# A change to a kernel

A Trainium2 kernel in Tile. Each change is traced through the code before it is run; then its result is given, and at the end why.

## The inputs

From the reference program:

~~~python
D_MODEL = 1024
BATCH = 1
SEQ = 512
DEPTH = 2
SSM_GROUP = 16
N_GROUPS = D_MODEL // SSM_GROUP
SSM_STATE = 64
N_HEADS = 16
HEAD_DIM = D_MODEL // N_HEADS
ATTN_DIM = N_HEADS * HEAD_DIM
D_FF = 4 * D_MODEL
Q_BLOCK = 128
N_A_LAYERS = DEPTH // 2
N_B_LAYERS = DEPTH - N_A_LAYERS
RMS_EPS = 1e-6
DT_MIN = 1e-3
DT_MAX = 1e-1
DEPTH_2 = 1
MEM_LEN = 256
DIFF_HEADS = 8
DIFF_HEAD_DIM = 64
DIFF_V_DIM = 2 * DIFF_HEAD_DIM
DIFF_QK_WIDTH = DIFF_HEADS * 2 * DIFF_HEAD_DIM
DIFF_WIDTH = DIFF_HEADS * DIFF_V_DIM
CONV_WIDTH = D_MODEL
CONV_K = 3
MEM_HEADS = 4
MEM_HEAD_DIM = 256
MEM_WIDTH = MEM_HEADS * MEM_HEAD_DIM
N_BRANCH = 3
D_FF_2 = 4 * D_MODEL
NORM_EPS = 1e-6
MASK_VALUE = -1e30
SPLIT_SIZES = (DIFF_QK_WIDTH, DIFF_QK_WIDTH, DIFF_WIDTH, 3 * CONV_WIDTH, MEM_WIDTH, N_BRANCH * D_MODEL)
SPLIT_POINTS = tuple(int(v) for v in np.cumsum(SPLIT_SIZES)[:-1])
PROJ_WIDTH = int(sum(SPLIT_SIZES))
_drawn_inputs = setup_inputs
def setup_inputs(seed=0):
    out = dict(first_inputs(seed))
    for name, value in second_inputs(seed + 1).items():
        if name != "x":
            out[name + "_2"] = value
    return out
def setup_inputs(seed=0):
    import zlib
    import numpy as np
    out = dict(_drawn_inputs(seed))
    spreads = {}
    factors = {'ssm_a_re': 64.0,
     'norm_mem_g_2': 8.0,
     'q_norm_g_2': 6.577,
     'k_norm_g_2': 6.163,
     'lam_k1_2': 2.997,
     'lam_q2_2': 24.141,
     'lam_k2_2': 64.0,
     'subln_g_2': 11.855,
     'mq_norm_g_2': 8.0,
     'mk_norm_g_2': 8.0,
     'norm_mlp_g_2': 3.802}
    for name, (base, spread) in spreads.items():
        noise = np.random.default_rng([zlib.crc32(name.encode()), seed]).standard_normal(out[name].shape)
        drawn = base * np.exp(spread * noise) if base else spread * noise
        out[name] = __import__('jax').numpy.asarray(drawn.astype(out[name].dtype))
    for name, factor in factors.items():
        out[name] = (out[name] * factor).astype(out[name].dtype)
    return out
~~~

## The kernel

This version passes the check below. Parts that the changes do not touch are left out, as marked.

~~~python
import math
from contextlib import ExitStack
import numpy as np
import concourse.bass as bass
import concourse.tile as tile
from concourse import mybir
F32 = mybir.dt.float32
F32R = mybir.dt.float32r
I32 = mybir.dt.int32
AF = mybir.ActivationFunctionType
ALU = mybir.AluOpType
AX = mybir.AxisListType
P = 128
S = 512
D = 1024
M = 256
EPS = 1e-6
NEG = -1e30
MAGIC = 12582912.0
# ... lines 20 to 25 stand in the diff
NT = (1, 2, 3, 5, 7)
# ... lines 27 to 33 stand in the diff
DF = (1,)
WL = (1, 1)
FILL = (9, 0, 2, 0, 1, 1, 0, 0, 2, 3, 0, 1, 1, 0, 1, 1, 0, 0, 0, 0, 2, 0, 1, 1, 0, 0, 0, 0, 0, 1, 0, 0, 2, 0, 1, 1, 0, 0, 1, 0, 0, 0, 0, 0, 6, 0, 2, 2, 0, 2, 6, 5, 1, 3)
MULT, ADD, SUB, MAX, MIN = ALU.mult, ALU.add, ALU.subtract, ALU.max, ALU.min
C_MSK, C_SH, C_SF, C_LT, C_HM, C_END = 0, 128, 176, 224, 230, 246
GAINS = ("mlp0", "mlp1", "kv", "mix1", "fin", "mix2", "mlp2", "mem")
G_OFF = {n: 8 * i for i, n in enumerate(GAINS)}
O_QN, O_KN, O_SUB, O_MQ, O_MK, O_BG, O_CW, O_BF, O_END = 64, 65, 66, 67, 69, 71, 95, 119, 120
def const_pack():
    c = np.zeros((P, C_END), np.float32)
    r = np.arange(P)
    c[:, C_MSK:C_MSK + 128] = np.where(r[None, :] > r[:, None], NEG, 0.0)
# ... lines 46 to 66 left out
def layout(**a):
# ... lines 68 to 74 left out
    o["xT"] = c(x.T.reshape(8, P, S).transpose(1, 0, 2))
    o["xU"] = c(x.reshape(64, 8, 64, 16)[:, ::-1].transpose(1, 3, 2, 0).reshape(P, 64, 64))
    o["memT"] = c(f("mem_2")[0].T.reshape(8, P, M).transpose(1, 0, 2))
    def pair(v):
        return v.reshape((32, 2, 64) + v.shape[2:]).transpose(
            (1, 2, 0) + tuple(range(3, 1 + v.ndim))).reshape((P, 32) + v.shape[2:])
    pa = np.empty((P, 3, 32), np.float32)
    pa[:, 0] = pair(np.broadcast_to(f("ssm_log_dt")[0][:, None], (64, 64)))
    pa[:, 1] = pair(f("ssm_a_re")[0])
    pa[:, 2] = pair(f("ssm_a_im")[0])
    o["spA"] = pa
    o["spB"] = np.stack([pair(f("ssm_b_re")[0]), pair(f("ssm_b_im")[0])], axis=1)
    o["spC"] = np.stack([pair(f("ssm_c_re")[0].transpose(0, 2, 1)),
                         pair(f("ssm_c_im")[0].transpose(0, 2, 1))], axis=1)
# ... lines 89 to 96 left out
    for n, v in zip(GAINS, (f("mlp_norm")[0], f("mlp_norm")[1], f("kv_norm"), f("mix_norm")[1], f("final_norm"),
# ... lines 98 to 111 left out
    def stat(w):
        kk, n = w.shape
        return c(w.reshape(kk // D, 8, P, n // P, P).transpose(3, 0, 2, 1, 4))
    def mov(w):
        return c(w.reshape(4, 2, P, 2, S).transpose(3, 0, 2, 1, 4))
    wg = f("ssm_w_glu")[0].reshape(4, 8, 2, 16, 2 * D).transpose(0, 2, 1, 3, 4).reshape(D, 2 * D)
    o["glu"] = stat(wg)
    for l in range(2):
        o[f"w1_{l}"] = stat(f("mlp_w1")[l])
        o[f"w2_{l}"] = stat(f("mlp_w2")[l])
# ... lines 122 to 125 left out
    o["wv"] = mov(kvf[:, D:2 * D])
# ... lines 127 to 140 left out
class Ctx:
    def __init__(self, nc, tc, a):
        self.nc, self.tc, self.a = nc, tc, a
        self.es, self.pe_ = ExitStack(), ExitStack()
        self.cp = self.pool(self.es, "cp", 1)
        self.wp = self.pool(self.es, "wp", 2)
        self.sm = self.pool(self.es, "sm", 2)
        self.zp = self.pool(self.es, "zp", 16)
        self.pm = self.pool(self.es, "pm", 2, space=bass.MemoryType.PSUM)
        self.tp = self.pa = None
        self.due = []
        self.rest = nc.vector
        self.n = 0
    def pool(self, es, n, b, **k):
        return es.enter_context(self.tc.tile_pool(name=n, bufs=b, **k))
    def close(self):
        self.pe_.close()
        self.es.close()
    def nm(self, s):
# ... lines 160 to 166 stand in the diff
        return self.zp.tile([P, S], dt, tag="z", name=self.nm(s))
    def ps(self, s="ps"):
        return self.pa.tile([P, S], F32, tag="at", name=self.nm(s))
    def psum(self, bufs, banks=0):
        self.pe_.close()
        self.pa = self.pool(self.pe_, "pa", bufs, space=bass.MemoryType.PSUM, reuse_waits="tile")
        if banks:
            t = [self.pa.tile([P, S], F32, tag=f"bank{i}", name=self.nm("bank"), bufs=1) for i in range(5)]
            self.bank = [(t[2 * i], t[2 * i + 1], t[4][:, 256 * i:256 * i + 256]) for i in range(2)]
    def acc(self, s="acc"):
        return self.pm.tile([P, S], F32, tag="acc", name=self.nm(s))
    def macc(self, s="macc"):
        return self.pq.tile([P, S], F32, tag="mem", name=self.nm(s))
# ... lines 180 to 190 left out
    def load_more(self):
        nc = self.nc
        nc.sync.dma_start(self.cst, self.a["cst"])
        nc.scalar.copy(self.ident_r, self.ident)
        nc.scalar.copy(self.mask_r, self.cst[:, C_MSK:C_MSK + 128])
        nc.scalar.copy(self.sel, self.cst[:, C_SH:C_LT])
    def gain(self, n):
        return self.pc[:, G_OFF[n]:G_OFF[n] + 8]
# ... lines 199 to 211 left out
    def rsqrt(self, out, ms, pool, shape):
        y = pool.tile(shape, F32, name=self.nm("rq_y"), tag=f"rq_y{shape[1]}")
        p = pool.tile(shape, F32, name=self.nm("rq_p"), tag=f"rq_p{shape[1]}")
        self.newton(out, ms, y, p)
    def exp(self, out, x, pool, shape):
        v = self.nc.vector
        w = shape[1]
        mk = lambda n, dt=F32: pool.tile(shape, dt, name=self.nm(n), tag=f"{n}{w}")
        k, r, acc, xc, sc = mk("ek"), mk("er"), mk("ea"), mk("ex"), mk("es", I32)
        v.tensor_scalar(xc, x, -87.0, 88.0, MAX, MIN)
# ... lines 222 to 226 left out
        for f in (720, 120, 24, 6, 2, 1):
            v.scalar_tensor_tensor(acc, acc, 1.0 / f, r, ADD, MULT)
        v.tensor_scalar(sc, k, 127.0, 8388608.0, ADD, MULT)
        v.scalar_tensor_tensor(out, acc, 1.0, sc.bitcast(F32), ADD, MULT)
    def hilo(self, src, hi, lo):
        self.nc.scalar.copy(hi, src)
        self.nc.vector.tensor_tensor(lo, src, hi.bitcast(F32), SUB)
    def raw(self, ap):
        w = self.wp.tile([P, 8, 128], F32, tag="wraw", name=self.nm("wraw"), bufs=4)
        self.nc.sync.dma_start(w.rearrange("p a b -> p (a b)"), ap.rearrange("p a b -> p (a b)"))
        return w
    def plan(self):
# ... lines 239 to 245 stand in the diff
        v("wv", 0, "kv")
        o.append(("wf", (0, 0), "kv"))
        v("wv", 1, "kv")
        for m in range(8):
            o.append(("wk", (m, 0), "kv"))
            o.append(("wq", (m, 0), "mix1"))
        o.extend(("wo", (m, 0), None) for m in range(8))
        mlp(1)
        v("wvd", 0, None)
        v("wvd", 1, None)
        win = lambda m: o.append(("win", (m, 0), None))
# ... lines 257 to 261 left out
        o.extend(("wao", (m, 0), None) for m in range(8))
        for n in range(24):
            win((24, 40, 32)[n % 3] + n // 3)
        for br, w in ((2, "wmo"), (1, "wco")):
            for m in range(8):
                win(56 + 8 * br + m)
                o.append((w, (m, 0), None))
        o.extend(("woo", (m, 0), None) for m in range(8))
        mlp(2)
        self.order, self.used, self.now, self.ready, self.steps, self.at = o, 0, 0, {}, [], []
        t = 0
# ... lines 273 to 285 stand in the diff
        if gain is not None:
            sh = list(ap.shape)
            o = sh[1] * idx[1]
            f = w.rearrange("p a b -> p (a b)").rearrange("p (a b) -> p a b", a=sh[1])
            g = self.gain(gain)[:, o:o + sh[1]] if sh[1] < 8 else self.gain(gain)
# ... lines 291 to 298 stand in the diff
    def narrow(self, w, e):
        hi, lo = (self.t(n, F32R).rearrange("p (a b) -> p a b", b=128) for n in ("nhi", "nlo"))
        self.nc.scalar.copy(hi, w)
        e.tensor_tensor(lo, w, hi.bitcast(F32), SUB)
        return hi, lo
    def combine(self, i, name, idx):
# ... lines 305 to 316 stand in the diff
            g_.tensor_tensor(q(B[0], 1), q(B[0], 0), q(B[0], 1), ADD)
        def s2():
            r["s1"] = self.narrow(q(B[0], 1), g_)
# ... lines 320 to 326 stand in the diff
        def s6():
            r["s3"], r["s2"] = cut(self.wide(B[0], v))
        def s7():
            r["s4"] = self.narrow(q(A[0], 1), v)
        return s0, s1, s2, s3, s4, s5, s6, s7
    def supply(self, t):
        self.now = max(self.now, t)
        while self.steps and self.steps[-1][0] <= self.now:
            self.steps.pop()[2]()
    def weights(self, key):
        assert self.order[self.used] == key, (self.order[self.used], key)
        self.supply(self.at[self.used])
        self.used += 1
        return self.ready.pop(self.used - 1) if key[2] != PAIR else self.ready[self.used - 1]
    def later(self, n, fn):
        self.due.append([n, fn])
    def tick(self):
        now = []
        for d in self.due:
            d[0] -= 1
            if d[0] <= 0:
                now.append(d)
        self.due = [d for d in self.due if d[0] > 0]
        for d in now:
            d[1]()
    def flush(self):
        while self.due:
            self.tick()
    def group(self, name, idx, xs, fold=None, p=None):
        p, run = self.begin(name, idx, xs, fold, p)
        run(0, 8 * len(idx))
        return p
    def begin(self, name, idx, xs, fold=None, p=None):
        pe = self.nc.tensor
        self.tick()
        p = self.acc() if p is None else p
        last = 8 * len(idx) - 1
        w = {}
        def run(k0, k1):
            for i in range(k0, k1):
                if i // 8 not in w:
                    w[i // 8] = self.weights((name, idx[i // 8], fold))
                hi, lo = w[i // 8]
                k = i % 8
                if k and k % 2 == 0:
                    self.supply(self.now + 1)
                xh, xl = xs[0][i], xs[1][i]
                pe.matmul(p, hi[:, k], xh, start=i == 0, stop=False)
                pe.matmul(p, hi[:, k], xl, start=False, stop=False)
                pe.matmul(p, lo[:, k], xh, start=False, stop=i == last)
        return p, run
    def tokens(self, name, xs, half, fold=None, each=None):
        pe = self.nc.tensor
        acc = [self.ps("acv") for _ in range(4)]
        for kp in range(4):
            self.tick()
            hi, lo = self.weights((name, (half, kp), fold))
            wv = [w.rearrange("p a b -> p (a b)") for w in (hi, lo)]
            for kk in range(2):
                k = 2 * kp + kk
                wh, wl = (w[:, 512 * kk:512 * kk + 512] for w in wv)
                for t in range(4):
                    tk = slice(128 * t, 128 * t + 128)
                    xh, xl = xs[0][k][:, tk], xs[1][k][:, tk]
                    pe.matmul(acc[t], xh, wh, start=k == 0, stop=False)
                    pe.matmul(acc[t], xh, wl, start=False, stop=False)
                    pe.matmul(acc[t], xl, wh, start=False, stop=k == 7)
            if each is not None:
                each(kp)
        return acc
    def split(self, h, g=None, sums=()):
        v, s_ = self.nc.vector, self.nc.scalar
        hi, lo = [], []
        acc = [self.u("ssum") for _ in sums]
        sq = [self.u("sq") for _ in range(4)] if sums else None
        for m in range(8):
            a, b = self.x("xh"), self.x("xl")
            if g is None:
                self.hilo(h[m], a, b)
# ... lines 406 to 408 left out
            hi.append(a)
            lo.append(b)
            for i, (f, e) in enumerate(sums):
                q = sq[(len(sums) * m + i) % 4] if m else acc[i]
                s_.activation(q, h[m], AF.Square, scale=1.0 if f is None else f[:, m:m + 1])
                if m:
                    e.tensor_tensor(acc[i], acc[i], q, ADD)
        return (hi, lo), acc
    def halves(self, x, e):
        hi, lo = self.t("sh", F32R), self.t("sl", F32R)
        self.nc.scalar.copy(hi, x)
        e.tensor_tensor(lo, x, hi.bitcast(F32), SUB)
        return hi, lo
    def colsum(self, acc):
        p = self.ps("csum")
        for t in range(4):
            for i, x in enumerate(acc):
# ... lines 426 to 428 left out
    def allsum(self, acc):
        p = self.ps("rbp")
        for i, x in enumerate(acc):
            self.nc.tensor.matmul(p, self.ones_r, x, start=i == 0, stop=i == 1)
        return p
    def small(self, n, w=4):
        return self.sm.tile([P, w], F32, tag=f"{n}{w}", name=self.nm(n))
    def diag(self, col):
        v = self.nc.vector
        dg, r = [], self.sm.tile([P, 2, 4], F32R, name=self.nm("dgc"), tag="dgc")
# ... lines 439 to 445 left out
    def bcast(self, dg, name="rb"):
        p = self.allsum(dg)
        rb = self.t(name)
        self.nc.scalar.copy(rb, p)
# ... lines 450 to 455 left out
    def glu(self, x, zs):
        v, s_ = self.nc.vector, self.nc.scalar
        for m in range(8):
            early = self.ps if m < 2 else self.acc
            pg = self.group("glu", [(8 + m, 0)], zs, p=early())
            th = self.t("th")
            s_.activation(th, pg, AF.Tanh, scale=0.5)
            pv = self.group("glu", [(m, 0)], zs, p=early())
# ... lines 464 to 466 left out
    def mlp(self, h, n, out=None):
        v, s_, g_, pe = self.nc.vector, self.nc.scalar, self.nc.gpsimd, self.nc.tensor
        xs, (sq,) = self.split(h, self.gain(f"mlp{n}"), ((None, EM and g_ or v),))
        R = {}
        L, H = slice(0, 256), slice(256, 512)
        def n0():
            R["q"] = self.halves(sq, g_)
        def n1():
            R["d"] = self.diag(self.rcol(self.colsum(R["q"])))
        def n2():
            R["b"] = self.bcast(R["d"])
            while pend:
                hidden(*pend.pop(0))
# ... lines 480 to 571 stand in the diff
        out = [Y[:, 0:128], Z, Y[:, 128:512], X]
        for qb in (1, 3, 0, 2):
            L = 128 * (qb + 1)
            for i, (l, r) in enumerate(pairs):
                pe.matmul(out[qb], l[:, 128 * qb:128 * qb + 128], r[:, 0:L], start=i == 0, stop=False,
                          skip_group_check=True)
            pe.matmul(out[qb][:, L - 128:L], self.ident_r, self.mask_r, start=False, stop=True,
                      skip_group_check=True)
        return out
    def softmax(self, sc, scale=None):
        v, s_ = self.nc.vector, self.nc.scalar
        X, Y, Z = (self.t(n) for n in ("px", "py", "pz"))
        o = [Y[:, 0:128], Z[:, 0:256], Y[:, 128:512], X]
        nm, su, rs = self.small("nm"), self.small("su"), self.small("rs")
        nm2 = nm if scale is None else self.small("nm2")
        for qs in ((1,), (3, 0, 2)) if scale is not None else ((1,), (3,), (0,), (2,)):
            for qb in qs:
                v.tensor_reduce(nm[:, qb:qb + 1], sc[qb], AX.X, MAX, negate=True)
            if scale is not None:
                c = slice(1, 2) if len(qs) == 1 else slice(0, 4)
                v.tensor_tensor(nm2[:, c], nm[:, c], scale[:, c], MULT)
            for qb in qs:
                c = slice(qb, qb + 1)
# ... lines 595 to 598 left out
    def transposed(self, pr, s, z=None):
        pe = self.nc.tensor
        X, Y, Z = self.bank[s]
        Z = Z if z is None else z
        o = [X, Y[:, 0:384], Z, Y[:, 384:512]]
# ... lines 604 to 607 left out
        hl = []
        for p, w in ((X, 512), (Y, 512), (Z, 256)):
            a, b = (self.t(n, F32R)[:, :w] for n in ("ph", "pl"))
            self.hilo(p, a, b)
            hl.append((a, b))
        return [hl[0], tuple(x[:, 0:384] for x in hl[1]), hl[2], tuple(x[:, 384:512] for x in hl[1])]
    def pv(self, o, pt, vh, vl):
        pe = self.nc.tensor
        for kb in range(4):
            ah, al = pt[kb]
            d = o[:, 128 * kb:512]
            pe.matmul(d, vh[kb], ah, start=kb == 0, stop=False, skip_group_check=True)
            pe.matmul(d, vh[kb], al, start=False, stop=False, skip_group_check=True)
            pe.matmul(d, vl[kb], ah, start=False, stop=kb == 3, skip_group_check=True)
    def normed(self, h, rb, g=None):
        v, xs = self.nc.vector, ([], [])
        def each(kp):
            for m in (2 * kp, 2 * kp + 1):
                n = self.u("xn")
# ... lines 627 to 632 left out
                self.hilo(n, x, y)
                xs[0].append(x)
                xs[1].append(y)
        return xs, each
    def token_parts(self, acc, rc):
        v, s_ = self.nc.vector, self.nc.scalar
# ... lines 639 to 646 left out
    def head_parts(self, acc, rc):
        v, s_ = self.nc.vector, self.nc.scalar
        out = []
        for t in range(4):
            out.append([])
            for i in range(2):
                w = self.t("vhl", F32R)
                hi, lo = (w.rearrange("p (h x d) -> p h x d", x=2, d=64)[:, :, x] for x in range(2))
                src = acc[t][:, 256 * i:256 * i + 256].rearrange("p (h d) -> p h d", d=64)
                s_.activation(hi, src, AF.Copy, scale=rc[:, t:t + 1])
                v.scalar_tensor_tensor(lo, src, rc[:, t:t + 1], hi.bitcast(F32), MULT, SUB)
                out[t].append(w)
        return out
    def pv2(self, o, pt, vs):
        pe = self.nc.tensor
        for kb in range(4):
            ah, al = pt[kb]
            c = slice(128 * kb, 512)
            pe.matmul(o[:, c], vs[kb], ah, start=kb == 0, stop=False, skip_group_check=True)
            pe.matmul(o[0:64, c], vs[kb][:, 0:64], al, start=False, stop=kb == 3, skip_group_check=True)
    def fox(self, h):
        nc, v, s_, g_, pe = self.nc, self.nc.vector, self.nc.scalar, self.nc.gpsimd, self.nc.tensor
        a = self.a
        xs, (sq,) = self.split(h, None, ((None, v),))
        c = self.cst
        lt = lambda i: c[:, C_LT + i:C_LT + i + 1]
        N = {}
        hd = self.dp.tile([8, P, S], F32, name="hd")
        def n0():
            N["q"] = self.halves(sq, v)
# ... lines 677 to 683 left out
        for i, f in zip(NF, (n0, n1, n2)):
            self.later(i, f)
        acc = self.tokens("wv", xs, 0, "kv")
        rc = N["c"]
        vs = [self.head_parts(acc, rc)]
        p = self.group("wf", [(0, 0)], xs, "kv")
        rb = N["b"]
        xn, each = self.normed(h, lambda: rb)
# ... lines 692 to 695 left out
        s_.activation(f1, f1, AF.Exp, scale=-1.0)
        s_.activation(f1, f1, AF.Ln, bias=self.ones[:, 0:1])
        v.scalar_tensor_tensor(f1, f0, 0.0, f1, MIN, SUB)
        v.tensor_tensor_scan(f0, self.ones[:, 0:1].to_broadcast([P, S]), f1, 0.0, MULT, ADD)
        fh = self.t("fh", F32R)
        s_.copy(fh, f0)
        v.tensor_tensor(f1, f0, fh.bitcast(F32), SUB)
        L, R = self.t("L"), self.t("R")
        v.tensor_scalar(L, fh.bitcast(F32), lt(0), lt(2), MULT, ADD)
        v.scalar_tensor_tensor(L, f1, lt(1), L, MULT, ADD)
        v.tensor_scalar(R, fh.bitcast(F32), lt(3), lt(5), MULT, ADD)
        v.scalar_tensor_tensor(R, f1, lt(4), R, MULT, ADD)
        ha, hb = slice(0, 64), slice(64, 128)
        qb_, kb_ = [], []
        for i in range(2):
            qa, qb = self.t("qa", F32R), self.t("qb", F32R)
            s_.copy(qa[hb], L[hb])
            s_.copy(qb[ha], L[ha])
            qb_.append((qa, qb))
            kb_.append((self.t("ka", F32R), self.t("kb", F32R)))
        vs.append(self.head_parts(self.tokens("wv", xs, 1, "kv", each), rc))
        kq = {}
        def keys(m):
            ka, kb = kb_[m % 2]
            p, run = self.begin("wk", [(m, 0)], xn, "kv")
            run(0, 4)
            yield
            run(4, 8)
            k0, k1 = self.u("k0", F32R), self.u("k1", F32R)
            for t, src, dst in ((k0, ha, hb), (k1, hb, ha)):
                s_.copy(t[src], p[src])
                s_.copy(t[dst], p[src])
            v.tensor_tensor(ka[ha], p[ha], k0[ha].bitcast(F32), SUB)
            v.tensor_tensor(kb[hb], p[hb], k1[hb].bitcast(F32), SUB)
            g_.tensor_scalar(ka[hb], R[hb], c[hb, C_HM + 2 * m:C_HM + 2 * m + 1], None, MULT)
# ... lines 731 to 746 left out
        oh, ol, part = [], [], []
# ... lines 748 to 762 left out
        more = fillers()
# ... lines 764 to 773 left out
        self.rest = WL[0]and g_ or v
        with self.tc.manual_schedule(engines={mybir.EngineType.PE}):
            sf = head(0)
            for n in range(16):
# ... lines 778 to 789 left out
                pv, lo = self.ps("pv"), self.t("olo")
# ... lines 791 to 794 left out
                if i:
                    a1, b1 = self.t("oh", F32R), self.t("ol", F32R)
# ... lines 797 to 809 left out
        self.rest = v
# ... lines 811 to 813 left out
    def square_parts(self, z, fast=False):
        g_ = self.nc.gpsimd
        q, hi, lo = self.t("sq"), self.t("qh", F32R), self.t("ql", F32R)
# ... lines 817 to 823 left out
    def rms(self, qs, half, width, put, back=True, when=WH):
# ... lines 825 to 827 left out
        R = {}
# ... lines 829 to 865 left out
    def ssm(self, es):
        nc, tc, a = self.nc, self.tc, self.a
        v, g_, s_, pe = nc.vector, nc.gpsimd, nc.scalar, nc.tensor
        zq = self.pool(es, "zq", 1)
        self.mp = self.pool(es, "mp", 1)
        sp = self.pool(es, "sp", 1)
        s2 = self.pool(es, "s2", 2)
# ... lines 873 to 893 left out
        early = lambda n: self.x(n, F32).rearrange("p (a b) -> p a b", b=16)
# ... lines 895 to 900 left out
        self.room = lambda n, q: sp.tile([P, 16, 64], F32R, name=n, tag=f"xu{q}", bufs=1)
# ... lines 902 to 910 left out
        ldt, are, aim = pa[:, 0], pa[:, 1], pa[:, 2]
        T = sp.tile([P, 8, 256], F32, name="tt")
        hr, hi = (sp.tile([P, 8, 128], F32, name=f"hb{j}") for j in range(2))
# ... lines 914 to 924 left out
        def small(n, w):
            return sp.tile([P, w], F32, name=n)
        pr_ = self.ps("ssps")
        for q in range(4):
            sq = qt("sq", ("zr", "zi")[q % 2]).rearrange("p a b -> p (a b)").rearrange("p (g c) -> p g c", c=64)
# ... lines 930 to 947 left out
        for _ in range(2):
            g_.tensor_tensor(rho8, rho8, rho8, MULT)
        W = 3 * 32
# ... lines 951 to 985 left out
        nr, den, t1, t2 = small("nr", 32), small("den", 32), small("t1", 32), small("t2", 32)
        be = sp.tile([P, 2, 32], F32, name="be")
# ... lines 988 to 1010 left out
        x1 = qt("lbx", "zx")[:, 0:2].rearrange("p a b -> p (a b)").rearrange("p (j g) -> p j g", g=32)
        b0, b1 = (be[:, i:i + 1].to_broadcast([P, 8, 32]) for i in range(2))
# ... lines 1013 to 1029 left out
        def tw(n, b=1):
            return s2.tile([P, 8, 64], F32, name=self.nm(n), tag=n, bufs=b)
# ... lines 1032 to 1063 left out
        def ztaps(Q):
# ... lines 1065 to 1079 left out
            kk = s2.tile([P, 16, 16], F32, name=self.nm("kk"), tag="kk")
# ... lines 1081 to 1092 left out
        def states(Q):
            wt, kts, kk = st[Q]["w"]
# ... lines 1095 to 1109 left out
        def taps(Q):
            kk = st[Q]["k"]
# ... lines 1112 to 1160 left out
        def gelu(Q):
            y = st[Q]["y"]
            zt = [s2.tile([P, S], F32, name=self.nm("zt"), tag="zt") for _ in range(2)]
            for hf in range(2):
# ... lines 1165 to 1167 left out
                for g2 in range(2):
                    src = p.rearrange("p (j g c) -> p j g c", g=2, c=64)[:, :, g2]
# ... lines 1170 to 1178 left out
        with tc.manual_schedule(engines={mybir.EngineType.DVE, mybir.EngineType.Pool}):
            inputs(0)
            outputs(0)
            c3, s3 = (t.rearrange("p (l g) -> p l g", g=32)[:, 1:3].unsqueeze(3) for t in (cs, sn))
# ... lines 1183 to 1233 left out
    def mem_kv(self):
        nc, v, s_, g_, pe, a = self.nc, self.nc.vector, self.nc.scalar, self.nc.gpsimd, self.nc.tensor, self.a
        self.mkd = self.dp.tile([4, P, S], F32, name="mkd")
        self.mvd = self.dp.tile([4, P, S], F32, name="mvd")
        mt, first = [], None
        for i in range(4):
# ... lines 1240 to 1242 left out
            first = first or self.raw(a["wmk"][0, 0])
# ... lines 1244 to 1267 left out
        late = None
        for h in range(4):
            z = tmp("mz")
            for j in range(2):
                w = first or self.raw(a["wmk"][2 * h + j, 0])
                first = None
# ... lines 1274 to 1279 left out
                if j and late is not None:
                    late()
                    late = None
# ... lines 1283 to 1288 left out
            def late(q=q, h=h):
                p = self.macc("msum")
                colsums(p, q, 0, True, True)
                s_.copy(mks[:, :, h], p[:, 0:2])
# ... lines 1293 to 1296 left out
        hi, lo = [], []
# ... lines 1298 to 1308 left out
        for half in range(2):
            acc = [self.macc("mv") for _ in range(2)]
            for kp in range(4):
                w = self.raw(a["wmv"][half, kp]).rearrange("p a b -> p (a b)")
                wl = self.wp.tile([P, 8, 128], F32R, tag="wraw", name=self.nm("wmvl"), bufs=4).rearrange("p a b -> p (a b)")
                wh = self.scratch("wmh", ("zx", "zy")[kp % 2]).rearrange("p a b -> p (a b)")
# ... lines 1315 to 1329 left out
    def second(self, h):
        nc, v, s_, g_, pe, a = self.nc, self.nc.vector, self.nc.scalar, self.nc.gpsimd, self.nc.tensor, self.a
# ... lines 1332 to 1336 left out
        xs, (sq1, sq2) = self.split(h, gg, ((None, v), (gf, g_)))
# ... lines 1338 to 1357 left out
        N = {}
# ... lines 1359 to 1376 left out
        def n4():
            rb1 = self.bcast(N["d1"], "rb1")
            for m in range(8):
                x2 = self.t("x2")
# ... lines 1381 to 1384 left out
        acc = self.tokens("wvd", xs, 0)
        vh, vl = self.token_parts(acc, rc)
        xn, each = self.normed(h, lambda: N["b"], gg)
        acc = self.tokens("wvd", xs, 1, None, each)
# ... lines 1389 to 1391 left out
        xs = xn
# ... lines 1393 to 1397 left out
        def steps(run):
# ... lines 1399 to 1422 left out
        sq = [None] * 4
        def prepare(hd):
            b, j = hd // 2, hd % 2
            q0, q1 = zs.pop(4 * b + j)
            z = zs.pop(4 * b + 2 + j)
            p = self.rbc(rhs[b], 2 + j, False)
            v.scalar_tensor_tensor(z, z, pc[:, O_KN:O_KN + 1], p, MULT, MULT)
            k0, k1 = self.t("k0", F32R), self.t("k1", F32R)
            la, lb = kls[hd % 2]
            for k, l, src, dst in ((k0, la, ha, hb), (k1, lb, hb, ha)):
                s_.copy(k[src], z[src])
                s_.copy(k[dst], z[src])
                v.tensor_tensor(l[src], z[src], k[src].bitcast(F32), SUB)
            qk[hd] = (q0, k0, la), (q1, k1, lb)
# ... lines 1437 to 1467 left out
        more = fillers()
# ... lines 1469 to 1477 left out
        self.rest = WL[1] and g_ or v
# ... lines 1479 to 1522 left out
        self.rest = v
# ... lines 1524 to 1530 left out
        while len(zm) < 8:
            fill(1)
            if len(zm) in (3, 6) and len(oh) < 4 * (len(zm) // 3):
                for hd in range(len(oh), len(oh) + 4):
# ... lines 1535 to 1537 left out
                    self.hilo(oraw[hd], x, y)
# ... lines 1539 to 1544 left out
        def merge(w, ins, br):
            for m in range(8):
                if (br, m) not in ths:
                    list(gate(br, m))
                th = ths.pop((br, m))
                p = self.group(w, [(m, 0)], ins)
# ... lines 1551 to 1557 left out
        for i in range(4):
# ... lines 1559 to 1561 left out
            self.hilo(t, x, y)
# ... lines 1563 to 1565 left out
        def mprepare(hd):
# ... lines 1567 to 1573 left out
            self.hilo(kr, kh, kl)
# ... lines 1575 to 1583 left out
        def conv(n):
            m, i = n // 3, n % 3
            cw = lambda k: pc[:, O_CW + 8 * k + m:O_CW + 8 * k + m + 1]
            p = self.group("win", [((24, 40, 32)[i] + m, 0)], xs)
            if i == 0:
                cv[m] = self.t("cx")
                s_.copy(cv[m], p)
            elif i == 1:
# ... lines 1592 to 1594 left out
                v.scalar_tensor_tensor(y[:, 1:], c[:, :S - 1], cw(1), y[:, 1:], MULT, ADD)
                v.scalar_tensor_tensor(y[:, 2:], c[:, :S - 2], cw(0), y[:, 2:], MULT, ADD)
                cv[m] = y
            else:
# ... lines 1599 to 1601 left out
                self.hilo(y, x, l)
# ... lines 1603 to 1605 left out
        def fill(n):
            for _ in range(n):
                jobs.pop(0)()
# ... lines 1609 to 1611 left out
        for hd in range(4):
            kh, kl, q = mqk.pop(hd)
            nm, su, rs = self.small("nm"), self.small("su"), self.small("rs")
            pts = []
            for i in range(2):
                p = self.ps("msc")
                for u in range(2):
# ... lines 1619 to 1621 left out
                    for j in range(2):
                        tq = slice(128 * qb, 128 * qb + 128)
                        jk = slice(M * j, M * j + M)
                        for l, r in ((q[j][0], kh), (q[j][0], kl), (q[j][1], kh)):
                            pe.matmul(o, l[:, tq], r[:, jk], start=n == 0, stop=n == 5, skip_group_check=True)
                            n += 1
                v.tensor_reduce(nm[:, 2 * i:2 * i + 2], p.rearrange("p (u m) -> p u m", m=M), AX.X, MAX, negate=True)
                rq = N["mq"][:, :, hd]
                v.tensor_tensor(nm[:, 2 * i:2 * i + 2], nm[:, 2 * i:2 * i + 2], rq[:, 2 * i:2 * i + 2], MULT)
                e = self.t("mp")
                for u in range(2):
                    qb = 2 * i + u
                    s_.activation(e[:, M * u:M * u + M], p[:, M * u:M * u + M], AF.Exp, bias=nm[:, qb:qb + 1],
# ... lines 1635 to 1642 left out
            for mb in range(2):
                p = self.ps("mpt")
# ... lines 1645 to 1648 left out
                self.hilo(p, x, y)
# ... lines 1650 to 1653 left out
            for dt in range(2):
                p = self.ps("mo")
                cs = slice(M * (hd % 2) + 128 * dt, M * (hd % 2) + 128 * dt + 128)
# ... lines 1657 to 1663 left out
                self.hilo(p, x, y)
# ... lines 1665 to 1674 left out
        ms_, _ = self.split(mrg)
        for m in range(8):
            p = self.group("woo", [(m, 0)], ms_)
            v.scalar_tensor_tensor(out[m], p, 0.5, out[m], MULT, ADD)
        return out
INS = ("cst", "idb", "bcs", "xT", "xU", "memT", "spA", "spB", "spC", "gd", "gB", "pcol", "lamv", "glu", "w1_0", "w2_0", "w1_1",
       "w2_1", "w1_2", "w2_2", "wk", "wv", "wf", "wq", "wo", "win", "wvd", "wmk", "wmv", "wao", "wco", "wmo", "woo")
def program(nc, tc, a):
    K = Ctx(nc, tc, a)
    K.load_consts()
    K.plan()
    K.dp = K.es.enter_context(tc.tile_pool(name="dp", bufs=1, space=bass.MemoryType.DRAM))
    with ExitStack() as es:
        K.x2d = K.dp.tile([8, P, S], F32, name="x2d")
        with tc.manual_schedule(engines={mybir.EngineType.PE}):
            zs = K.ssm(es)
    with ExitStack() as es:
        K.hp = K.pool(es, "hp", AHEAD + 1, reuse_waits="tile")
        K.ones_r = K.pool(es, "op", 1, reuse_waits="tile").tile([P, 128], F32R, name="ones_r")
        nc.scalar.copy(K.ones_r, K.ones)
        K.tp = K.pool(es, "tp", 1, reuse_waits="tile")
        K.psum(6)
        h = []
        for m in range(8):
            x = K.t("x")
            nc.sync.dma_start(x, a["xT"][:, m])
            h.append(x)
        K.glu(h, zs)
        K.mlp(h, 0)
        K.fox(h)
        K.mlp(h, 1)
        h = K.second(h)
        K.mlp(h, 2, out=a["y"])
    K.close()
def kernel(**inputs):
# ... lines 1710 to 1716 left out
    a["y"] = nc.dram_tensor("y", (P, 8, S), F32, kind="ExternalOutput").ap()
# ... lines 1718 to 1721 left out
    return np.ascontiguousarray(y.transpose(2, 1, 0).reshape(1, S, D))
~~~

## The check

Each version is built for the chip and then run in the instruction-level simulator with its race detector on. The run must end, and the outputs must be finite and agree with the reference within bounds. A version can fail by a data race, a semaphore race, a deadlock, NaN or inf, wrong values, a read of memory that it has not written, or a refusal by the build. The simulator fills memory that was never written with NaN and refuses most reads of bytes that still belong to an earlier tile. Tile gives a tile its slot at its first write; tiles of one tag take their slots in the order in which the code first writes them, while other ready work may be reordered; a deadlock over slots is found when the kernel is built.

## Change 1, to the kernel above

~~~diff
--- before.py
+++ after.py
@@ -20,6 +20,7 @@
 LAM_INIT = 0.8 - 0.6 * math.exp(-0.3 * 0)
 AHEAD = 2
 UBUFS = 10
+TB = 62
 SQ = (0, 1, 2, 3)
 WH = (3, 5, 7)
 WO = (4, 6, 8)
@@ -27,7 +28,11 @@
 NF = (1, 2, 5)
 NM = (1, 2, 3)
 PAIR = "pair"
-LEAD = ((-15, -14, -13, -11, -10, -9, -7, -6), (-7, -6, -5, -4, -3, -3, -2, -1), (-9, -8, -7, -6, -5, -4, -3, -2))
+LEAD = ((-15, -14, -13, -11, -10, -9, -7, -6), (-11, -10, -9, -8, -7, -6, -4, -3), (-7, -6, -5, -4, -3, -3, -2, -1),
+        (-9, -8, -7, -6, -5, -4, -3, -2), (-9, -8, -7, -6, -5, -4, -3, -2), (-9, -8, -7, -6, -5, -4, -3, -2))
+PL = (0, 0, 0, 0, 0)
+XT = 12
+XN = ("a11", "s1", "a12")
 PAIRED = (0, 4, 1, 5, 2, 6, 3, 7)
 EM = 1
 VX = (0, 0)
@@ -160,7 +165,7 @@
         self.n += 1
         return f"{s}_{self.n}"
     def t(self, s="t", dt=F32):
-        return self.tp.tile([P, S], dt, tag="t", name=self.nm(s), bufs=58 - UBUFS)
+        return self.tp.tile([P, S], dt, tag="t", name=self.nm(s), bufs=TB - UBUFS)
     def u(self, s="u", dt=F32):
         return self.tp.tile([P, S], dt, tag="u", name=self.nm(s), bufs=UBUFS)
     def x(self, s, dt=F32R):
@@ -239,7 +244,10 @@
         o = [("glu", (m + d, 0), None) for m in range(8) for d in (8, 0)]
         def mlp(n):
             for c in range(4):
-                o.extend((f"w1_{n}", (8 * c + m, 0), None) for m in PAIRED)
+                if c:
+                    o.extend((f"w1_{n}", (8 * c + m, 0), PAIR) for m in range(4))
+                else:
+                    o.extend((f"w1_{n}", (m, 0), None) for m in PAIRED)
                 o.extend((f"w2_{n}", (m, c), PAIR) for m in range(0, 8, 2))
         mlp(0)
         v = lambda n, half, g: o.extend((n, (half, kp), g) for kp in range(4))
@@ -273,13 +281,17 @@
         for i, (name, idx, x) in enumerate(o):
             self.at.append(t)
             if x == PAIR:
-                self.steps.extend((t + d, i, f) for d, f in zip(LEAD[min(idx[0] // 2, 2)], self.combine(i, name, idx)))
+                self.steps.extend((t + d, i, f) for d, f in zip(LEAD[self.place(name, idx)], self.combine(i, name, idx)))
                 t += 7
             else:
                 self.steps.append((t - 4 * AHEAD, i, lambda i=i, name=name, idx=idx, x=x: self.parts(i, name, idx, x)))
                 t += 4
         self.steps.sort(key=lambda x: x[0])
         self.steps.reverse()
+    def place(self, name, idx):
+        if name[:2] == "w2":
+            return (0 if idx[1] == 0 else 1) if idx[0] == 0 else 2 if idx[0] == 2 else 3
+        return 4 if idx[0] % 8 == 0 else 5
     def parts(self, i, name, idx, gain):
         ap = self.a[name][idx]
         w = self.raw(ap)
@@ -291,8 +303,8 @@
             self.nc.gpsimd.tensor_tensor(f, f, g.unsqueeze(2).to_broadcast(sh), MULT)
         self.ready[i] = self.wide(w, self.rest)
     def wide(self, w, e):
-        hi = self.hp.tile([P, 8, 128], F32R, tag="whi", name=self.nm("whi"), bufs=AHEAD + 2)
-        lo = self.hp.tile([P, 8, 128], F32R, tag="wlo", name=self.nm("wlo"), bufs=AHEAD + 2)
+        hi = self.hp.tile([P, 8, 128], F32R, tag="whi", name=self.nm("whi"), bufs=AHEAD + 1)
+        lo = self.hp.tile([P, 8, 128], F32R, tag="wlo", name=self.nm("wlo"), bufs=AHEAD + 1)
         self.nc.scalar.copy(hi, w)
         e.tensor_tensor(lo, w, hi.bitcast(F32), SUB)
         return hi, lo
@@ -305,12 +317,13 @@
         v, g_ = self.nc.vector, self.nc.gpsimd
         r = self.ready[i] = {}
         A, B = [], []
-        half = (slice(0, 4), slice(4, 8))
+        half = (slice(0, 8, 2), slice(1, 8, 2)) if name[:2] == "w1" else (slice(0, 4), slice(4, 8))
+        both = "p (a x) b -> p x a b" if name[:2] == "w1" else "p (x a) b -> p x a b"
         q = lambda t, k: t[:, half[k]]
         def cut(hl):
             return [tuple(x[:, k] for x in hl) for k in half]
         def s0():
-            B.append(self.raw(self.a[name][idx[0] + 1, idx[1]]))
+            B.append(self.raw(self.a[name][idx[0] + (4 if name[:2] == "w1" else 1), idx[1]]))
             A.append(self.raw(self.a[name][idx]))
             r["a22"] = self.narrow(q(B[0], 1), v)
         def s1():
@@ -320,7 +333,7 @@
         def s3():
             r["a11"], r["a12"] = cut(self.wide(A[0], v))
         def s4():
-            w = B[0].rearrange("p (x a) b -> p x a b", x=2)
+            w = B[0].rearrange(both, x=2)
             v.tensor_tensor(w, w, q(A[0], 0).unsqueeze(1).to_broadcast([P, 2, 4, 128]), SUB)
         def s5():
             g_.tensor_tensor(q(A[0], 1), q(A[0], 1), q(B[0], 1), SUB)
@@ -480,92 +493,130 @@
         for i, f in zip(NM, (n0, n1, n2)):
             self.later(i, f)
         pend = []
-        part = {}
-        def hl(src, n, k, o, e=v):
-            if (n, k) not in part:
-                part[n, k] = self.t(n, F32R), self.t(n, F32R)
-            a, b = (x[:, 256 * o:256 * o + 256] for x in part[n, k])
+        def hl(src, B, n, k, o, new):
+            if (n, k) not in B:
+                B[n, k] = new(n), new(n)
+            a, b = (x[:, 256 * o:256 * o + 256] for x in B[n, k])
             s_.copy(a, src)
-            e.tensor_tensor(b, src, a.bitcast(F32), SUB)
+            v.tensor_tensor(b, src, a.bitcast(F32), SUB)
             return a, b
-        F, B = {}, {}
-        def hidden(src, k, half):
-            e = self.t("e")
-            v.scalar_tensor_tensor(e, src, 0.0, R["b"], MAX, MULT)
-            s_.activation(e, e, AF.Square)
-            if not half:
-                t = self.u("t1")
-                F[k] = e, t
-                B[11, k] = hl(e[:, L], "b1", k, 0)
-                v.tensor_tensor(t[:, L], e[:, H], e[:, L], SUB)
-                B["t1", k] = hl(t[:, L], "b1", k, 1)
-                return
-            e1, t = F.pop(k)
-            x, y = self.t("b2", F32R), self.t("b2", F32R)
+        E = [(v, g_)[i] for i in PL]
+        def first(e, B, k, new):
+            t = self.u("t1")
+            B[11, k] = hl(e[:, L], B, "b1t", k, 0, new)
+            E[0].tensor_tensor(t[:, L], e[:, H], e[:, L], SUB)
+            B["t1", k] = hl(t[:, L], B, "b1t", k, 1, new)
+            return e, t
+        def second(e1, t, e, B, k, new):
+            x, y = new("b2"), new("b2")
             self.hilo(e, x, y)
             B[21, k], B[22, k] = (x[:, L], y[:, L]), (x[:, H], y[:, H])
             z = self.u("t2")
-            v.tensor_tensor(z[:, L], e[:, H], t[:, L], SUB)
-            v.tensor_tensor(z[:, H], e[:, L], z[:, L], SUB)
-            x, y = self.t("t24", F32R), self.t("t24", F32R)
-            self.hilo(z, x, y)
+            E[1].tensor_tensor(z[:, L], e[:, H], t[:, L], SUB)
+            E[2].tensor_tensor(z[:, H], e[:, L], z[:, L], SUB)
+            x, y = new("t24"), new("t24")
+            s_.copy(x, z)
+            E[3].tensor_tensor(y, z, x.bitcast(F32), SUB)
             B["t2", k], B["t4", k] = (x[:, L], y[:, L]), (x[:, H], y[:, H])
-            v.tensor_tensor(t[:, H], e1[:, H], e[:, H], SUB)
-            B["t3", k] = hl(t[:, H], "t3", k // 2, k % 2)
-        def product(p, w, b, start, stop=False):
+            E[4].tensor_tensor(t[:, H], e1[:, H], e[:, H], SUB)
+            B["t3", k] = hl(t[:, H], B, "t3t", k // 2, k % 2, new)
+        def product(p, w, B, b, start):
             hi, lo = w
             for k in range(4):
                 xh, xl = B[b, k]
                 for i, (l, r) in enumerate(((hi, xh), (hi, xl), (lo, xh))):
                     pe.matmul(p, l[:, k], r, start=start and k == i == 0, stop=k == 3 and i == 2, skip_group_check=True)
+        def pair(key, B, sink):
+            self.tick()
+            w = self.weights(key)
+            X, Y, Z, V = self.ps("sx")[:, L], self.ps("sy")[:, L], self.ps("sz")[:, L], self.acc("sv")[:, L]
+            x1, x2 = self.u("sp"), self.u("sq")
+            for p, a, b, start, do in (
+                    (X, "a11", 11, True, lambda: sink.early(11, X, x1[:, L])),
+                    (Y, "s1", "t1", True, lambda: sink.early(22, Y, x1[:, H])),
+                    (Z, "a12", 21, True, lambda: sink.late(11, Z)),
+                    (X, "s2", "t2", False, lambda: sink.early(12, X, x2[:, L])),
+                    (V, "a22", "t4", True, lambda: sink.early(21, V, x2[:, H])),
+                    (Y, "s4", 22, False, lambda: sink.late(12, Y)),
+                    (X, "s3", "t3", False, lambda: (sink.late(22, X), sink.late(21, X)))):
+                product(p, w[a], B, b, start)
+                do()
+                if a != "s3":
+                    self.supply(self.now + 1)
+                    if a in XN:
+                        next(more, None)
+        class Add:
+            def __init__(_, h1, h2):
+                _.o = {11: h1[:, L], 12: h1[:, H], 21: h2[:, L], 22: h2[:, H]}
+            def early(_, q, p, x):
+                if q == 21:
+                    return v.tensor_tensor(_.o[q], p, _.o[q], ADD)
+                s_.copy(x, p)
+                g_.tensor_tensor(_.o[q], _.o[q], x, ADD)
+            def late(_, q, p):
+                v.tensor_tensor(_.o[q], p, _.o[q], ADD)
+        class Hidden:
+            def __init__(_, k):
+                _.k, _.x, _.e1, _.e2 = k, {}, self.t("e"), self.t("e")
+                _.o = {11: _.e1[:, L], 12: _.e1[:, H], 21: _.e2[:, L], 22: _.e2[:, H]}
+            def early(_, q, p, x):
+                _.x[q] = x
+                s_.copy(x, p)
+            def late(_, q, p):
+                o = _.o[q]
+                v.tensor_tensor(o, p, _.x[q], ADD)
+                v.scalar_tensor_tensor(o, o, 0.0, o, MAX, MULT)
+                if q == 12:
+                    _.f = first(_.e1, B, _.k, new)
+                if q == 21:
+                    second(*_.f, _.e2, B, _.k, new)
+        new = lambda n: self.t(n, F32R)
+        XB, F, B, G = {}, {}, {}, self.gain(f"mlp{n}")
+        def hidden(src, k, half):
+            e = self.t("e")
+            v.scalar_tensor_tensor(e, src, 0.0, R["b"], MAX, MULT)
+            s_.activation(e, e, AF.Square)
+            if half:
+                second(*F.pop(k), e, B, k, new)
+            else:
+                F[k] = first(e, B, k, new)
+        room = [0]
+        def place(n):
+            room[0] += 1
+            return self.t(n, F32R) if room[0] <= XT else self.x(n)
+        def prepare():
+            for k in range(4):
+                e = []
+                for m in (2 * k, 2 * k + 1):
+                    e.append(self.t("xn"))
+                    v.scalar_tensor_tensor(e[-1], h[m], G[:, m:m + 1], R["b"], MULT, MULT)
+                yield
+                f = first(e[0], XB, k, place)
+                yield
+                second(*f, e[1], XB, k, place)
+                yield
+        more = prepare()
         with self.tc.manual_schedule(engines={mybir.EngineType.PE}):
             for c in range(4):
-                for m in PAIRED:
-                    p = self.group(f"w1_{n}", [(8 * c + m, 0)], xs)
-                    if "b" in R:
-                        hidden(p, m % 4, m // 4)
-                    else:
-                        u = self.t("u")
-                        s_.copy(u, p)
-                        pend.append((u, m % 4, m // 4))
-                part.clear()
+                B.clear()
+                for k in range(4):
+                    if c:
+                        pair((f"w1_{n}", (8 * c + k, 0), PAIR), XB, Hidden(k))
+                        continue
+                    for m in (k, k + 4):
+                        p = self.group(f"w1_{n}", [(m, 0)], xs)
+                        if "b" in R:
+                            hidden(p, k, m // 4)
+                            next(more)
+                        else:
+                            u = self.t("u")
+                            s_.copy(u, p)
+                            pend.append((u, k, m // 4))
                 for m in range(0, 8, 2):
-                    self.tick()
-                    w = self.weights((f"w2_{n}", (m, c), PAIR))
-                    h1, h2 = h[m], h[m + 1]
-                    X, Y, Z, V = self.ps("sx")[:, L], self.ps("sy")[:, L], self.ps("sz")[:, L], self.acc("sv")[:, L]
-                    x1, x2 = self.u("sp"), self.u("sq")
-                    def copied(p, x, o):
-                        s_.copy(x, p)
-                        g_.tensor_tensor(o, o, x, ADD)
-                    def added(p, o):
-                        v.tensor_tensor(o, p, o, ADD)
-                    def nxt():
-                        self.supply(self.now + 1)
-                    product(X, w["a11"], 11, True)
-                    copied(X, x1[:, L], h1[:, L])
-                    nxt()
-                    product(Y, w["s1"], "t1", True)
-                    copied(Y, x1[:, H], h2[:, H])
-                    nxt()
-                    product(Z, w["a12"], 21, True)
-                    added(Z, h1[:, L])
-                    nxt()
-                    product(X, w["s2"], "t2", False)
-                    copied(X, x2[:, L], h1[:, H])
-                    nxt()
-                    product(V, w["a22"], "t4", True)
-                    added(V, h2[:, L])
-                    nxt()
-                    product(Y, w["s4"], 22, False)
-                    added(Y, h1[:, H])
-                    nxt()
-                    product(X, w["s3"], "t3", False)
-                    added(X, h2[:, H])
-                    added(X, h2[:, L])
+                    pair((f"w2_{n}", (m, c), PAIR), B, Add(h[m], h[m + 1]))
                     if c == 3 and out is not None:
-                        self.nc.sync.dma_start(out[:, m], h1)
-                        self.nc.sync.dma_start(out[:, m + 1], h2)
+                        self.nc.sync.dma_start(out[:, m], h[m])
+                        self.nc.sync.dma_start(out[:, m + 1], h[m + 1])
     def scores(self, pairs, s):
         pe = self.nc.tensor
         X, Y, Z = self.bank[s]
~~~

### Trace

1. Hunks in order.
 - Constants: `TB = 62`, six `LEAD` rows, `PL`, `XT = 12`, `XN`.
 - `t()`: tag "t" goes from 48 to `TB - UBUFS` = 52 slots of 2048 B.
 - `plan`: w1 of chunks c = 1..3 becomes four PAIR entries; lead rows are chosen by `place`.
 - `wide`: tags whi and wlo go from 4 to 3 slots.
 - `combine`: w1 halves are stepped slices, and the partner tile is idx+4.
 - `mlp`: new `first`/`second`/`pair`/`Add`/`Hidden`, generator `prepare`, operand dict XB in tags "t" and "z", and w2 through `pair`.

2. Space. Tag "t" grows by 4 × 2048 = 8192 B. whi and wlo each lose one tile of 8·128·4 = 4096 B, together 8192 B. The total is unchanged, so there is no refusal for room.

3. Are the weights taken in the planned order? The order for c = 0 is `m in PAIRED` = 0,4,1,5,2,6,3,7, and the code loops `for m in (k, k + 4)`, which gives the same list. For c ≥ 1 the key `(8 * c + k, 0), PAIR` matches `(8 * c + m, 0), PAIR`. The assert in `weights` holds. Every lead is at most -1, so each piece of a pair is emitted before its first product.

4. Do three whi slots suffice?
 - An ordinary group at t has its part emitted at t-8, so the live tiles are those of t, t+4 and t+8, which is three.
 - In steady pairs the next pair's second tile is asked for at +4, after the third product (a12) has read the tile it replaces.
 - With row 1 the w2 tile is asked for at the +6 supply of a pair, just before that pair's s3 product. The copy waits for that product, which needs nothing from it. No cycle comes from this tag.

5. Algebra of `Hidden`. `early` stores a partial sum and `late` adds to it, then forms max(o,0)·o. XB carries h·G·b, so the squared ReLU needs no later scale. The stepped halves with partner idx+4 agree with XB, whose index k joins h[2k] and h[2k+1] as the two K halves. Nothing wrong is visible here.

6. Does `prepare` read h before w2 changes it? `NM = (1, 2, 3)`, and each group ticks once at its start, so `R["b"]` exists from the third group on. Groups 3..8 make six `next(more)` calls, which finish k = 0 and k = 1. The first w2 pair, called W here (m = 0, adding into h[0], h[1]), makes three calls for k = 2, which reads h[4], h[5]. W2 (m = 2) makes the three for k = 3, reading h[6], h[7]. All reads precede the changes in code order.

7. Tag "z". `place` is called 8+6+8+6 = 28 times. The first 12 go to tag "t" (8 for k = 0, then b1t and b2 of k = 1) and 16 go to `x`. The first x request is in the sixth `next`, after the last group that reads xs. The 16 slots of zp match it.

8. Tag "t" in chunk 0, 52 slots. Lasting tiles:
 - h: 8.
 - `rb`: 1, read by `prepare` until k = 3 has made its xn.
 - B: b1t 8, b2 8, t24 8, t3t 4 = 28, read by all four w2 pairs.
 - XB: 12, read until c = 3.

 The sum is 49, which leaves 3 slots. Each `narrow` takes two ("nhi", "nlo"), and each `prepare` round takes two "xn".

9. Does it stall before W? W's three narrows are asked for at -15, -13 and -6. Before the last group's `hidden`: h 8, rb 1, B 24, one e, XB 10, xn 2, narrow 6 = 52, which is full. The new e waits, but W's products a11 and s1 need only b1t, which exists. They free two slots; the `E[4]` subtraction, which waits for no slot, frees the older e, and the same in XB frees an xn. With reordering this point can get through, ending with W's products 5 and 6 freeing a22 and s4.

10. What is asked for next, in code order?
 - `self.weights(key)` of W supplies time t. W2 has place 2, `LEAD[2]` starts at -7, and its time is t+7, so its s0 falls at t exactly: `r["a22"] = self.narrow(q(B[0], 1), v)`, 2 tiles.
 - After product a11 and the t+1 supply, the seventh `next` makes `e.append(self.t("xn"))` twice.
 - The t+2 supply then emits W2's s2: `r["s1"] = self.narrow(q(B[0], 1), g_)`, 2 tiles.

 So the first-write order is W2.a22 (2), xn (2), W2.s1 (2).

11. Count with all of W's own narrows already released: 49 + 2 (W2.a22) = 51; the first xn makes 52; the second xn needs a 53rd slot.

12. Can any holder leave?
 - h is the residual, and B is read by W2, W4 and W6.
 - XB is read by the w1 pairs of c = 1..3.
 - `rb` is an operand of the waiting xn itself.
 - The first xn has among its readers the `E[4]` subtraction, which also reads the second xn.
 - W2.a22 is released by W2's fifth product. PE is under `manual_schedule`, so that follows W2's second product, which reads W2.s1. W2.s1's tiles come after the second xn in the tag's first-write order.

 The ring is: xn(2) → release of W2.a22 → W2 product s1 → W2.s1's slot → xn(2).

13. Can reordering break the ring? Other ready work may move, but tiles of one tag are first written in code order, so W2.s1 cannot pass the second xn, and W2.a22 cannot be put behind it. The tile `rb` is certainly of this tag (`rb = self.t(name)` in `bcast`). Left-out users of the tag could only add to the 49.

14. Remaining places. PSUM: `pair` takes three "at" tiles of six and one acc of two; X is reopened with start=False after its copy, which Tile orders. The Trainium skill says a matmul without `first_mm` accumulates where the bit is set, and ScalarE and VectorE accesses leave the bits alone, so the sums continue. gpsimd touches only SBUF tiles in `Add.early`. Chunks c ≥ 1 need at most 48 + 2 + 2 = 52 in the w2 pairs, without rb or xn, and can proceed.

15. Weighing: the values and rules look sound. The slot demand in the first MLP's first w2 pair exceeds 52 by one, with a ring that no allowed reordering opens. The forecast is a deadlock over the slots of tag "t", found when the kernel is built.

Verdict before the run: it deadlocks (chance of passing: 17 in 100).

### Result

The version deadlocked.

~~~text
DeadlockException: Deadlock detected!
Tile rsqr_2822_15246 (needed by I-15247, InstMemset from kernel.py::893) is waiting for a slot of tag 'rsqr' of pool 'sm' (bufs=2); all of that tag's slots are held by rsqr_2649_14489, rsqr_2719_14789.
Tile wraw_552_2988 (needed by I-2989, InstDMACopy from kernel.py::241) is waiting for a slot of tag 'wraw' of pool 'wp' (bufs=4); all of that tag's slots are held by wraw_494_2705, wraw_495_2707, wraw_522_2830, wraw_523_2832.
Tile xn_505_2736 (needed by I-2737, InstTensorScalarPtr from kernel.py::592) is waiting for a slot of tag 't' of pool 'tp' (bufs=52); all of that tag's slots are held by b1t_400_2338, b1t_401_2339, b1t_416_2399, b1t_417_2400, b1t_431_2459, b1t_432_2460, b1t_445_2514, b1t_446_2515, b1t_477_2634, b1t_478_2635, b1t_480_2642, b1t_481_2643, b2_403_2348, b2_404_2349, b2_425_2444, b2_426_2445, b2_447_2521, b2_448_2522, b2_461_2577, b2_462_2578, b2_484_2677, b2_485_2678, b2_489_2691, b2_490_2692, nhi_496_2709, nlo_497_2710, rb_397_2332, t24_406_2355, t24_407_2356, t24_428_2451, t24_429_2452, t24_450_2 [cut]
If the tiles on a line above must be live at the same time, raise bufs= for their tag or give some of them another tag.
  line 1769, in kernel: with tile.TileContext(nc, schedule_with_timeline_sim=True) as tc:
~~~

## Trying a fix

Step 12 found this ring: xn_505 needs a 53rd slot of tag t's 52, beside rb_397, nhi_496 and nlo_497; rsqr and wraw wait behind it. The message's holder list is cut. The two xn requested by `prepare` must leave tag t; tag u recycles without W2's products.

~~~diff
--- before.py
+++ after.py
@@ -589,5 +589,5 @@
                 e = []
                 for m in (2 * k, 2 * k + 1):
-                    e.append(self.t("xn"))
+                    e.append(self.u("xn"))
                     v.scalar_tensor_tensor(e[-1], h[m], G[:, m:m + 1], R["b"], MULT, MULT)
                 yield
~~~

The ring opens: `prepare` for k = 2 and 3 then takes only tags u and z. W2.s1 still meets 49 + 2 + 2 = 53, but `rb` leaves after the k = 3 xn, which wait for W2's first product and not its second. No space is added. The risk is tag u: about nine of its ten tiles are live around W, though several drain without PE. A further slot ring hidden behind this one remains possible. Chance of passing: 66 in 100.

The patched version passed the check.

The check now ends, and its races, finiteness and values pass; the patched version was not run on a chip. The patch cures the fault and keeps the whole change, at the price of room in tag u. "must leave tag t" is too strong: moving the `narrow` tiles out could also open the ring. "recycles without W2's products" is false of W2's `x1`, which copies its products. That rsqr waits "behind it" is only likely, since the lines that write it are left out.

## Why change 1 failed

The setting gives the rule: tiles of one tag are first written in code order. A slot returns only after its tile's last access, so the build deadlocks when a tile waits for a slot and no held slot can be freed without that tile or one behind it in the order. Before the change, the MLP had no XB tiles and no `prepare` among the `narrow` requests of a w2 pair.

On a chip. The build stops while the instructions are being ordered, so no program exists and nothing reaches a chip.

The trace in hindsight. Steps 10 to 12 decided it, on the sum of step 8, and the message names the tile they predicted. Step 9's "can get through" is borne out, since later tiles of the tag were placed. The run of the patched version supports step 5's algebra by its values, and step 14's claim that chunks c ≥ 1 "can proceed" on 52 slots, because `prepare` has ended by then and the patch leaves those chunks' tiles in tag "t" as they were. Step 13 mentions left-out users of the tag but does not rest on them.

To carry over. When a change adds long-lived tiles to a tag that short-lived tiles also use, add up the lasting tiles, then walk the first-write order and see whether a tile can wait while every held slot needs that tile, or one behind it, before it is freed.
